# A change to a kernel

A Trainium2 kernel in raw Bass. Each change is traced through the code before it is run; then its result is given, and at the end why.

## The inputs

From the reference program:

~~~python
D_MODEL = 1024
BATCH = 1
SEQ = 1024
DEPTH = 1
DEC_BATCH = 8
DEC_SEQ = 1
PAST_LEN = 512
PAGE_SIZE = 128
N_META = 16
N_HEADS = 16
N_KV_HEADS = 4
HEAD_DIM = 64
ATTN_WIDTH = N_HEADS * HEAD_DIM
IDX_HEADS = 4
IDX_DIM = 64
TOP_K_MAX = 256
Q_BLOCK = 128
D_INNER = 2 * D_MODEL
SSD_HEAD_DIM = 64
SSD_HEADS = D_INNER // SSD_HEAD_DIM
SSD_GROUPS = 4
HEADS_PER_GROUP = SSD_HEADS // SSD_GROUPS
D_STATE = 128
CONV_W = 4
CONV_DIM = D_INNER + 2 * SSD_GROUPS * D_STATE
CHUNK = 128
D_FF = ((8 * D_MODEL // 3 + 127) // 128) * 128
EPS = 1e-6
IN_SPLITS = (ATTN_WIDTH, N_KV_HEADS * HEAD_DIM, N_KV_HEADS * HEAD_DIM, IDX_HEADS * IDX_DIM, IDX_DIM, IDX_HEADS,
             D_INNER, CONV_DIM, SSD_HEADS, D_MODEL, D_MODEL)
IN_COLS = sum(IN_SPLITS)
kernel_name = "hybrid_dsa_ssd_macaron_step"
~~~

The reference program's inputs, by name, type and shape:

~~~text
x_prompt: float32 [1, 1024, 1024]
x_sample: float32 [8, 1, 1024]
cache_k: float32 [1, 40, 128, 4, 64]
cache_v: float32 [1, 40, 128, 4, 64]
cache_kidx: float32 [1, 40, 128, 64]
state_ssm: float32 [1, 8, 32, 64, 128]
state_conv: float32 [1, 8, 3, 3072]
page_table: int32 [8, 4]
meta_tokens: float32 [16, 1024]
g_ffn1: float32 [1, 1024]
w_ffn1_gate: float32 [1, 1024, 2816]
w_ffn1_up: float32 [1, 1024, 2816]
w_ffn1_down: float32 [1, 2816, 1024]
g_mix: float32 [1, 1024]
w_in: float32 [1, 1024, 9060]
g_q: float32 [1, 64]
g_k: float32 [1, 64]
conv_w: float32 [1, 4, 3072]
conv_b: float32 [1, 3072]
dt_bias: float32 [1, 32]
a_log: float32 [1, 32]
d_skip: float32 [1, 32]
g_ssd_norm: float32 [1, 2048]
w_attn_out: float32 [1, 1024, 1024]
w_ssd_out: float32 [1, 2048, 1024]
w_o: float32 [1, 1024, 1024]
g_ffn2: float32 [1, 1024]
w_ffn2_gate: float32 [1, 1024, 2816]
w_ffn2_up: float32 [1, 1024, 2816]
w_ffn2_down: float32 [1, 2816, 1024]
~~~

## The kernel

This version passes the check below. Parts that the changes do not touch are left out, as marked.

~~~python
import functools
from contextlib import ExitStack
import concourse.bass as bass
from concourse import mybir
ALU = mybir.AluOpType
ACT = mybir.ActivationFunctionType
F32 = mybir.dt.float32
F32R = mybir.dt.float32r
BF16 = mybir.dt.bfloat16
I32 = mybir.dt.int32
U32 = mybir.dt.uint32
AX_X = mybir.AxisListType.X
P = 128
D = 1024
KD = D // P
META, SEQ, NS = 16, 1024, 8
# ... lines 17 to 21 left out
HD, NH, NKV = 64, 16, 4
# ... lines 23 to 26 left out
DI, DSTATE, SH, SG = 2048, 128, 32, 4
CONVD = DI + 2 * SG * DSTATE
# ... lines 29 to 50 left out
        self.eng, self.sem, self.n = eng, sem, 0
# ... lines 52 to 60 left out
def build(nc, A, O):
    ctx = ExitStack()
    with ctx:
        ctx.enter_context(nc.allow_non_contiguous_dma(reason="small parameter vectors"))
        def sem(name):
            return ctx.enter_context(nc.semaphore(name))
        BASE = 16512
# ... lines 68 to 187 left out
        NB = CONVD // P
        NXB = DI // P
# ... lines 190 to 193 left out
        rss = a.take("rss", [P, SG, NS])
# ... lines 195 to 230 left out
        NCH = 1 + SEQ // P
        ttok = at("ttok", [P, NCH, TF], F32, ki2_off)
# ... lines 233 to 241 left out
        bcD = nc.dram_tensor("bcD", (NS, 2 * SG * DSTATE), F32).ap()
        vnD = O["v_sample"]
        setA = ctx.enter_context(nc.psum_tensor("setA", [P, 3, 512], F32))
        setB = ctx.enter_context(nc.psum_tensor("setB", [P, 3, 512], F32))
        bankC = ctx.enter_context(nc.psum_tensor("bankC", [P, 512], F32))
        bankD = ctx.enter_context(nc.psum_tensor("bankD", [P, 512], F32))
        SETS = [setA, setB]
        CD = [bankC, bankD]
# ... lines 250 to 280 left out
        def dst_cols(slot, tile=None):
            return (wraw if tile is None else tile)[:, slot, :].rearrange("p (k n) -> p k n", k=KD)
        def load_tile(sp, n, half, slot, src, first=False):
# ... lines 284 to 287 left out
        def split_tile(pool, n, half, slot, used=None, hi=None, lo=None):
# ... lines 289 to 292 left out
            pool.tensor_tensor(dst_cols(slot, hi), dst_cols(slot), ones[:, :].unsqueeze(1).to_broadcast([P, KD, P]),
# ... lines 294 to 301 left out
        def gemm_tile(pe, n, q, slot, ready=None, free=True, between=None):
            pe.wait_ge(w_split, n + 1)
            for c, (o, w) in enumerate(CH):
# ... lines 305 to 308 left out
                for k in range(KD):
                    mm = products(pe, SETS[slot][:, c, 0:w], whi[:, slot, bass.ts(k, P)],
# ... lines 311 to 315 left out
        def gemm_pair(pe, n, q, ready, between=None):
            pe.wait_ge(w_split, n + 1)
            for c, (o, w) in enumerate(CH):
                if ready is not None:
                    pe.wait_ge(ready[0], ready[1] + c + 1)
                for j in range(2):
# ... lines 322 to 325 left out
                    for k in range(KD):
                        mm = products(pe, SETS[j][:, c, 0:w], whi[:, j, bass.ts(k, P)], wlo[:, j, bass.ts(k, P)],
# ... lines 328 to 331 left out
        def pool_consts(pool, ch):
            for t, val in ((ident, 0.0), (ones, 1.0), (blk, 0.0), (tri, 1.0), (delta8, 0.0), (hm, 0.0), (rep, 1.0),
                           (eps, EPS)):
                ch.run(pool.memset(t[tuple(slice(None) for _ in t.shape)], val))
# ... lines 336 to 350 left out
        for h in range(2):
            hs = slice(h * HD, (h + 1) * HD)
            PARAMS.append((gq[hs, :], A["g_q"][0].rearrange("(p a) -> p a", a=1)))
            PARAMS.append((gk[hs, :], A["g_k"][0].rearrange("(p a) -> p a", a=1)))
# ... lines 355 to 365 left out
        def act_rows(act):
# ... lines 367 to 371 left out
            for i, (dst, _, r0, n) in enumerate(ROWS):
                act.activation(dst[:, :], setB[:, 0, r0:r0 + n], ACT.Identity).then_inc(g1_loaded if i == 0 else rows_evac, 1)
            for h in range(2):
                hs = slice(h * HD, (h + 1) * HD)
                act.activation(dsk[hs, :], skips[hs, :].rearrange("p (k h) -> p k h", h=2)[:, :, h], ACT.Identity)\
                    .then_inc(rows_evac, 1)
            act.activation(cw[:, :, :], setB[:, 1, 0:NTAPS].rearrange("p (j k) -> p k j", j=4), ACT.Identity)\
# ... lines 379 to 403 left out
        def act_round(act, r, c):
            o, w = CH[c]
            for half in range(2):
                ks = slice(4 * half, 4 * half + 4)
                act.wait_ge(hf_done, 6 * r + 2 * c + half + 1)
                act.activation(hhi[:, ks, o:o + w], hf[:, ks, o:o + w], ACT.Identity).then_inc(hr_done, 1)
# ... lines 410 to 435 left out
        def dve_low(v, r, c):
            o, w = CH[c]
            for half in range(2):
                ks = slice(4 * half, 4 * half + 4)
# ... lines 440 to 561 left out
        def dve_down(v, f, i):
            for m in range(KD):
                for c, (o, w) in enumerate(CH):
                    u = 3 * m + c
                    v.wait_ge(down_done, i * 24 + (f * 24 * NI + u + 1))
                    v.scalar_tensor_tensor(X[:, m, o:o + w], CD[u % 2][:, 0:w], 0.5, X[:, m, o:o + w],
                                           ALU.mult, ALU.add).then_inc(down_evac, 1)
        def dve_ffn(v, f, ch):
# ... lines 570 to 576 left out
            for c, (o, w) in enumerate(CH):
                for m in range(KD):
# ... lines 579 to 584 left out
                    v.scalar_tensor_tensor(X[:, m, o:o + w], CD[u % 2][:, 0:w], 0.5, X[:, m, o:o + w],
                                           ALU.mult, ALU.add).then_inc(down_evac, 1)
# ... lines 587 to 629 left out
        def act_dt_store(act):
# ... lines 631 to 636 left out
            act.dma_start(tokD[META:L, :].rearrange("(c p) f -> p c f", p=P), ttok[:, 1:NCH, :]).then_inc(acs_stored, 16)
        def pe_dt_tokens(pe):
            pe.wait_ge(acs_ready, 1)
            pe.wait_ge(tok_evac, NT + 1)
            for c in range(NCH):
# ... lines 642 to 645 left out
                if c in (4, NCH - 1):
                    mm.then_inc(tt_done, 1)
        def dve_dt(v, ch):
            v.wait_ge(gemm_evac[1], 3 * ORD_IN + 3)
            v.tensor_scalar(dtT[:, :], dtT[:, :], dtb[:, 0:1], None, ALU.add).then_inc(dt_step, 1)
# ... lines 651 to 653 left out
            v.tensor_scalar(dl[:, :], dt_t[:, :], 1.0, None, ALU.add).then_inc(dt_step, 1)
            v.wait_ge(dt_step, 3)
            ch.run(v.tensor_scalar(de[:, :], dt_t[:, :], 1.0, -1.0, ALU.add, ALU.add))
            ch.run(v.tensor_scalar(dn[:, :], de[:, :], 0.0, None, ALU.is_equal))
            ch.run(v.tensor_tensor(de[:, :], de[:, :], dn[:, :], ALU.add))
            v.wait_ge(dt_exp, 3)
            ch.run(v.tensor_tensor(dl[:, :], dl[:, :], dn[:, :], ALU.add))
# ... lines 661 to 663 left out
            ch.run(v.scalar_tensor_tensor(dtT[:, :], dtT[:, :], 0.0, dl[:, :], ALU.max, ALU.add))
# ... lines 665 to 667 left out
            for c in range(NCH):
                o, w = tok0(c)
                ch.step(v.tensor_tensor_scan(acsT[:, o:o + w], de[:, o:o + w], dn[:, o:o + w], 0.0, ALU.mult, ALU.add))
            v.tensor_copy(acsT[:, L:T], dn[:, L:T]).then_inc(acs_ready, 1)
        def dve_dt_tokens(v):
            v.wait_ge(tt_done, 2)
            v.tensor_copy(ttok[:, 0:5, 0:2 * SH], bankC[:, 0:320].rearrange("p (c f) -> p c f", f=64)).then_inc(tt_evac, 1)
            v.tensor_copy(ttok[:, 5:NCH, 0:2 * SH], bankD[:, 0:(NCH - 5) * 64].rearrange("p (c f) -> p c f", f=64))\
# ... lines 676 to 721 left out
        def pe_in(pe):
# ... lines 723 to 740 left out
            def index_scores(slot):
                for u in range(*IDX_SLOT[slot]):
                    t, h, o = IDX_UNITS[u]
                    pe.wait_ge(*((idx_relu, u - 1) if u >= 2 else (nrt_done, NU - 1 + u)))
                    hs = slice((h % 2) * HD, (h % 2) * HD + HD)
                    qn, n = QROWS[t], min(512, WID[t] - o)
                    pe.matmul(CD[u % 2][0:qn, 0:n], qiT[hs, h // 2, t * P:t * P + qn], ki2[hs, o:o + n],
# ... lines 748 to 768 left out
        def act_in(act):
# ... lines 770 to 772 left out
            def head_square(u, j, c):
# ... lines 774 to 778 left out
                act.activation(nsq[:, u % 2, 0:w], SETS[j % 2][:, c, 0:w], ACT.Square).then_inc(nsq_done, 1)
# ... lines 780 to 798 left out
            for j, (dst, k) in enumerate(HEADS):
# ... lines 800 to 802 left out
                for c, (o, w) in enumerate(CH):
# ... lines 804 to 807 left out
                    act.activation(flat(dst, k)[0:rows, o:o + w], SETS[j % 2][0:rows, c, 0:w], ACT.Identity)\
# ... lines 809 to 826 left out
            for j in range(2):
                for c, (o, w) in enumerate(CH):
                    act.wait_ge(gemm_done[j], 3 * (ORD_IN + 8) + c + 1)
                    act.activation(spill2[:, j, o:o + w], SETS[j][:, c, 0:w], ACT.Silu).then_inc(gemm_evac[j], 1)
# ... lines 831 to 841 left out
            def raw(b):
# ... lines 843 to 846 left out
                for c, (o, w) in enumerate(CH):
                    act.wait_ge(gemm_done[j], 3 * (q + i) + c + 1)
                    if c == 2:
                        act.activation(rtail[:, b, :], SETS[j][:, c, w - 24:w], ACT.Identity)
                    act.activation(xraw[:, j, 4 + o:4 + o + w], SETS[j][:, c, 0:w], ACT.Identity)\
                        .then_inc(gemm_evac[j], 1)
                act.wait_ge(gemm_evac[j], 3 * (q + i) + 3)
                act.activation(cv[:, j, 0:L], xraw[:, j, 1:1 + L], ACT.Identity, scale=cw[:, b, 0:1],
# ... lines 855 to 872 left out
        def spill_tile_pair(act, dst, func, q, m, i):
            for j in range(2):
                act.wait_ge(slot_out[j], m * 16)
                for c, (o, w) in enumerate(CH):
                    act.wait_ge(gemm_done[j], q * 3 + c + 1)
                    act.activation(spill[:, j, o:o + w], SETS[j][:, c, 0:w], func).then_inc(gemm_evac[j], 1)
                act.wait_ge(gemm_evac[j], q * 3 + 3)
                act.dma_start(dst[bass.ds(i * 256 + j * P, P), :], spill[:, j, :]).then_inc(slot_out[j], 16)
        def dve_in(v, ch):
# ... lines 882 to 916 left out
            for u, (t, h, o) in enumerate(IDX_UNITS):
# ... lines 918 to 922 left out
                else:
                    v.wait_ge(idx_acc, u)
                    v.scalar_tensor_tensor(dst, relu[0:qn, u % 2, 0:n], wi9[0:qn, t, h:h + 1], dst,
                                           ALU.mult, ALU.add).then_inc(idx_acc, 1)
# ... lines 927 to 958 left out
            def conv(b):
# ... lines 960 to 962 left out
                for tap in range(1, 4):
                    if tap > 1:
                        v.wait_ge(conv_step, 2 * b + tap - 1)
                    ins = v.scalar_tensor_tensor(out, xraw[:, j, 1 + tap:1 + tap + L], cw[:, b, tap:tap + 1], out,
                                                 ALU.mult, ALU.add)
# ... lines 968 to 979 left out
        GW = DI // SG
        HG = SH // SG
        GB = GW // P
# ... lines 983 to 1030 left out
        hs_ = a.take("hs", [P, 2, NXB, DSTATE])
        smb = a.take("smb", [P, 2, NXB, NS])
        bx = at("bx", [P, 2, NXB, DSTATE], F32, R1 + XB)
        bcb = at("bcb", [P, 2, 2 * SG * DSTATE], F32, WHI + 8192)
        hT = at("hT", [P, DI], F32, mboff)
        diag = at("diag", [P, NXB, P], F32, kidxg_off)
# ... lines 1037 to 1045 left out
        KEYS = [(i, slice(0, P)) for i in range(2 * NKV)] + [(i, slice(P, L)) for i in range(2 * NKV)]
        def query_high(act, t):
            qn = QROWS[t]
            for h in range(2):
                hs = slice(h * HD, h * HD + HD)
                if t >= 2:
                    act.wait_ge(s_done, NH * (t - 1))
                act.activation(query_tile(hs, t, h), qT[hs, :, t * P:t * P + qn], ACT.Identity).then_inc(qs_hi, 1)
        def key_high(act, i, part):
            i, cs = KEYS[i + 2 * NKV * part]
            kv, h = i // 2, i % 2
            act.activation(k2hi[h * HD:h * HD + HD, kv, cs], kT[kv % 2 * HD:kv % 2 * HD + HD, kv // 2, cs],
                           ACT.Identity).then_inc(k2_hi, 1)
# ... lines 1059 to 1123 left out
        def pool_attn(pool, ch):
            def query_low(t):
                qn = QROWS[t]
                for h in range(2):
                    hs, other = slice(h * HD, h * HD + HD), slice((1 - h) * HD, (1 - h) * HD + HD)
                    pool.wait_ge(qs_hi, 2 * t + h + 1)
                    pool.tensor_tensor(query_tile(other, t, h), qT[hs, :, t * P:t * P + qn],
                                       query_tile(hs, t, h).bitcast(F32), ALU.subtract).then_inc(qs_ready, 1)
                    pool.wait_ge(qs_ready, 2 * t + h + 1)
            def taps():
# ... lines 1134 to 1138 left out
                for j, x_ in enumerate(srcs):
                    dst = xss if j == 0 else ctmp
                    pool.tensor_tensor(dst[:, :, :], x_, cw[:, :, j:j + 1].to_broadcast([P, NB, NS]), ALU.mult)\
# ... lines 1142 to 1144 left out
                    other = cb[:, :].unsqueeze(2).to_broadcast([P, NB, NS]) if j == 0 else ctmp[:, :, :]
                    pool.tensor_tensor(xss[:, :, :], xss[:, :, :], other, ALU.add).then_inc(cs_step, 1)
                    n += 1
                    pool.wait_ge(cs_step, n)
            def heads(x):
                return x.rearrange("p (g k) n -> p g k n", g=SG)
            def by_group(row, s):
                return bcb[:, s, row * SG * DSTATE:(row + 1) * SG * DSTATE].rearrange("p (g n) -> p g n", g=SG)\
                    .unsqueeze(2).to_broadcast([P, SG, GB, DSTATE])
            def sample_state(b):
                s = b % 2
                pool.wait_ge(h0_loaded[s], 16 * (b // 2) + 16)
                ch.step(pool.tensor_tensor(hs_[:, s, :, :], hs_[:, s, :, :],
                                           smb[:, 1, :, b:b + 1].to_broadcast([P, NXB, DSTATE]), ALU.mult))
# ... lines 1159 to 1161 left out
                ch.run(pool.tensor_tensor(heads(bx[:, s, :, :]), by_group(0, s),
                                          smb[:, 0, :, b].rearrange("p (g k) -> p g k", g=SG).unsqueeze(3)
                                          .to_broadcast([P, SG, GB, DSTATE]), ALU.mult))
                pool.tensor_tensor(hs_[:, s, :, :], hs_[:, s, :, :], bx[:, s, :, :], ALU.add).then_inc(hn_ready, 1)
# ... lines 1166 to 1182 left out
            dskb = dsk[:, :].unsqueeze(2).to_broadcast([P, NXB, NS])
            pool.wait_ge(ys_red, NS)
            ch.run(pool.tensor_tensor(ysr[:, :, :], xss[:, 0:NXB, :], dskb, ALU.mult))
            ch.run(pool.tensor_tensor(ys[:, :, :], ys[:, :, :], ysr[:, :, :], ALU.add))
# ... lines 1187 to 1190 left out
            pool.memset(hT[:, :], 0.0).then_inc(hT_zero, 1)
            pool.wait_ge(s_idx, NS)
            pool.tensor_tensor(diag[:, :, :], ident[:, :].unsqueeze(1).to_broadcast([P, NXB, P]),
                               dsk[:, :].unsqueeze(2).to_broadcast([P, NXB, P]), ALU.mult).then_inc(hT_zero, 1)
# ... lines 1195 to 1197 left out
        def pe_attn(pe):
# ... lines 1199 to 1210 left out
            def scores(u):
# ... lines 1212 to 1222 left out
                for i in range((min(WID[t], FULL) + 511) // 512):
                    n = min(512, WID[t] - 512 * i)
                    for k2 in (k2hi, k2lo):
                        mm = pe.matmul(SETS[u % 2][:, i, 0:n], query(u), k2[:, kv_of(u), 512 * i:512 * i + n],
# ... lines 1227 to 1243 left out
            def values(u):
# ... lines 1245 to 1254 left out
                for b in range(nb):
                    kn = min(P, WID[t] - b * P)
                    mm = pe.matmul(SETS[u % 2][:, 2, 256:256 + HD], ptT[0:kn, u % 2, b, :],
# ... lines 1258 to 1326 left out
            for b in range(NB):
                mm = pe.transpose(SETS[b // 12][0:24, b % 12 // 4, b % 4 * P:(b % 4 + 1) * P], rtail[:, b, :], ident[:, :])
# ... lines 1329 to 1351 left out
            for pg in range(PAGES):
                mm = pe.transpose(bankC[:, pg * P:(pg + 1) * P], ps_[:, pg * P:(pg + 1) * P], ident[:, :])
# ... lines 1354 to 1369 left out
        def act_attn(act):
            act.wait_ge(mb_ready, NT - 2)
            act.wait_ge(tail_done, 1)
            for i in range(2):
                act.activation(csT[:, 12 * i:12 * i + 12, :], CD[i][:, 0:288].rearrange("p (b c) -> p b c", c=24),
                               ACT.Identity).then_inc(tail_evac, 1)
            def outputs(t):
                for half in range(2):
                    act.wait_ge(ot_done, 2 * t + half + 1)
                    if t < NT - 1:
                        act.activation(qT[:, 4 * half:4 * half + 4, t * P:(t + 1) * P],
                                       CD[half][:, :].rearrange("p (k q) -> p k q", q=P), ACT.Identity).then_inc(ot_evac, 1)
                    else:
                        act.activation(qT[:, 4 * half:4 * half + 4, FULL:L],
                                       CD[half][:, 0:P].rearrange("p (g q) -> p g q", q=QP)[:, :, 0:LAST], ACT.Identity)\
# ... lines 1385 to 1397 left out
            for u, (t, pos) in enumerate(AU):
# ... lines 1399 to 1407 left out
                act.activation(ptT[:, u % 2, 0:nb, :], bankC[:, 0:nb * P].rearrange("p (b q) -> p b q", q=P), ACT.Identity)\
# ... lines 1409 to 1428 left out
            for t in range(NT + 1):
# ... lines 1430 to 1432 left out
                act.activation(dst, CD[t % 2][0:w, 0:256], ACT.Identity).then_inc(kt_evac, 1)
            act.wait_ge(tail_done, 2)
            for i in range(2):
                act.activation(tailtok[i][:, :], SETS[i][0:24, :, :].rearrange("p a b -> p (a b)"), ACT.Identity)\
                    .then_inc(tail_evac, 1)
            act.wait_ge(tail_evac, 5)
            for i in range(2):
                cs_ = slice(i * HC, (i + 1) * HC)
                act.dma_start(O["conv_prompt"][0, 0][:, cs_], tailtok[i][LAST - 3:LAST, :]).then_inc(tail_saved, 16)
                act.dma_start(O["conv_sample"][0, :, 2][:, cs_], tailtok[i][LAST:24, :]).then_inc(tail_saved, 16)
            for u in range(2 * NS):
# ... lines 1444 to 1447 left out
                act.activation(kgT[:, b % 2, c, :], CD[u % 2][:, :], ACT.Identity).then_inc(s_kTe, 1)
# ... lines 1449 to 1453 left out
        def dve_attn(v, ch):
            for j in range(2):
                v.wait_ge(slot_out[j], CONV_OUT0)
            def mask(u):
# ... lines 1458 to 1463 left out
                if t == NT - 1:
# ... lines 1465 to 1470 left out
                    v.tensor_tensor_reduce(smx[:, s, FULL:L], stail[:, pos, :], mb8[:, FULL:L], -(HD ** -0.5), 3e38,
                                           ALU.add, ALU.min, low).then_inc(tl_evac, 1)
                    v.wait_ge(tl_evac, pos + 2)
                v.wait_ge(s_done, u + 1)
                v.tensor_tensor_reduce(smx[:, s, 0:w], SETS[s][:, :, :].rearrange("p a b -> p (a b)")[:, 0:w],
                                       bias, -(HD ** -0.5), low, ALU.add, ALU.min, nmax[:, s:s + 1]).then_inc(s_masked, 1)
            def result(u):
# ... lines 1478 to 1486 left out
                v.tensor_scalar(otok[:, t % 2, col:col + HD], SETS[u % 2][:, 2, 256:256 + HD],
# ... lines 1488 to 1496 left out
            def key_low(i, part):
                i, cs = KEYS[i + 2 * NKV * part]
                kv, h = i // 2, i % 2
                hs = slice(kv % 2 * HD, kv % 2 * HD + HD)
                v.wait_ge(k2_hi, 2 * NKV * part + 2 * kv + 2)
                v.tensor_tensor(k2lo[h * HD:h * HD + HD, kv, cs], kT[hs, kv // 2, cs], k2hi[hs, kv, cs].bitcast(F32),
                                ALU.subtract).then_inc(k2_ready, 1)
            def sample_sum(b):
                v.wait_ge(ys_done, b + 1)
                v.tensor_reduce(ys[:, :, b], bx[:, b % 2, :, :], AX_X, ALU.add).then_inc(ys_red, 1)
# ... lines 1507 to 1541 left out
            for h in range(4):
                hs = slice((h % 2) * HD, (h % 2) * HD + HD)
                ch.step(v.tensor_tensor(qz[:, :, h * NS:(h + 1) * NS], delta8[hs, :, :],
                                        qis[hs, h // 2, :].unsqueeze(1).to_broadcast([HD, NS, NS]), ALU.mult))
# ... lines 1546 to 1549 left out
            for b in range(NS):
                for c in range(2):
                    r0 = b * NH + c * 8
                    ins = v.tensor_tensor(qzz[:, 2 * b + c, r0:r0 + 8].rearrange("p (g h) -> p g h", h=2),
                                          qT[:, 4 * c:4 * c + 4, L + b:L + b + 1].to_broadcast([P, 4, 2]),
                                          hm[:, :].unsqueeze(1).to_broadcast([P, 4, 2]), ALU.mult)
            ins.then_inc(s_rdy, 1)
            v.wait_ge(ys_ss, 1)
            v.tensor_reduce(rss[:, :, :], setB[:, 2, 384:512].rearrange("p (g k b) -> p g b k", g=SG, b=NS), AX_X,
                            ALU.add).then_inc(ys_ss, 1)
            for b in range(NS):
# ... lines 1561 to 1564 left out
                if b == 1:
                    v.tensor_tensor(wrow[:, :].rearrange("p (h b) -> p h b", h=4),
                                    ident[0:NS, 0:NS].unsqueeze(1).to_broadcast([NS, 4, NS]),
                                    kis[:, HD:68].unsqueeze(2).to_broadcast([NS, 4, NS]), ALU.mult).then_inc(s_rdy, 1)
# ... lines 1569 to 1584 left out
            ch.step(v.tensor_scalar(ss_[:, 0:PAST], setB[:, 0, :], -(HD ** -0.5), None, ALU.mult))
            ch.run(v.tensor_scalar(ss_[:, PAST:PAST + 1], setB[:, 1, 0:1], -(HD ** -0.5), None, ALU.mult))
            v.tensor_reduce(smn[:, 0:1], ss_[:, 0:PAST + 1], AX_X, ALU.min).then_inc(s_sc, 1)
            v.wait_ge(s_relu, 3)
            v.tensor_copy(pown[:, :], ps_[:, PAST:PAST + 1].to_broadcast([P, NS])).then_inc(s_exp, 1)
            ch.run(v.reciprocal(smn[:, 2:3], smn[:, 1:2]))
            v.wait_ge(s_pT, 1)
            v.wait_ge(s_zero, 1)
            for c in range(2):
                v.tensor_copy(ptZ[:, 2 * c:2 * c + 2, PW:].rearrange("p g (b r) -> p g b r", r=P)[:, :, :, 0:NH],
                              bankC[:, c * 256:(c + 1) * 256].rearrange("p (g b r) -> p g b r", g=2, r=NH)).then_inc(s_pTe, 1)
            v.wait_ge(s_pT, 2)
            v.tensor_tensor(pnZ[:, :], bankD[0:NS, 0:P], rep[:, :], ALU.mult).then_inc(s_pTe, 1)
            v.wait_ge(s_pv, 1)
            v.tensor_scalar(osum[:, :], setA[:, 0, 0:256], smn[:, 2:3], None, ALU.mult).then_inc(s_pTe, 1)
            v.wait_ge(s_pv, 2)
            for c in range(2):
                for hf in range(2):
                    hs = slice(hf * HD, hf * HD + HD)
                    ch.step(v.tensor_copy(qT[hs, 4 * c:4 * c + 4, L:T],
                                          setA[hs, 1, c * P:(c + 1) * P]
                                          .rearrange("p (b j h) -> p j b h", b=NS, h=2)[:, 4 * c:4 * c + 4, :, hf]))
            phase_over(v, 0)
        ABC0 = BASE + 32768
        xc = [at("xc0", [P, NB, P], F32, ABC0 + SH * P * 4), at("xc1", [P, NB, P], F32, BASE + SH * P * 4)]
        abc = [at("abc0", [P, SH, P], F32, ABC0), at("abc1", [P, SH, P], F32, BASE)]
        zc = at("zc", [P, 2, NXB, P], F32, mboff + DI * 4)
        sums = at("sums", [P, SG, T], F32, mboff + DI * 4 + 2 * NXB * P * 4)
        es = at("es", [P, 2, HG, P], F32, WHI)
        ce = at("ce", [P, 2, HG, P], F32, WHI + 2 * HG * P * 4)
        a = Region(AR, dtT_off - 1024 - AR)
        xdt = a.take("xdt", [P, 2, GW])
        xw = a.take("xw", [P, 2, GW])
        btok = a.take("btok", [P, 2, P])
        cbm = a.take("cbm", [P, 2, P])
        ysq = a.take("ysq", [P, 2, GB, P])
        tc = a.take("tc", [P, 2, TF])
        ed = a.take("ed", [P, 2, SH])
        cd = a.take("cd", [P, 2, SH])
        z_loaded = [sem("z_loaded0"), sem("z_loaded1")]
        chunk_loaded = [sem("chunk_loaded0"), sem("chunk_loaded1")]
        (front_done, seg_ready, seg_exp, ce_exp, ce_ready, xdt_ready, m_ready, xw_ready, y_done, st_done,
         hc_done, h_added, y2_ready, ysq_ready, ssq_done, ssq_copied, small_ready, small_exp, root_done,
         rstd_ready, rss_in) = (sem("ssd_" + n) for n in (
# ... lines 1629 to 1635 stand in the diff
            with eng.Fori(0, (NCH - 3) // 2) as i:
                step(i * 2 + 2, 0, i + 1, i * 2 + 3)
                step(i * 2 + 3, 1, i + 1, i * 2 + 4)
            step(NCH - 1, 0, NCH // 2, None)
        def wait_u(eng, s, c, g, back):
            if isinstance(c, int) and 4 * c + g + 1 - back <= 0:
                return
            eng.wait_ge(s, c * 4 + (g + 1 - back))
        def following(c, g, nxt):
            return (c, g + 1) if g < SG - 1 else (None if nxt is None else (nxt, 0))
        def before(c, g, back):
            if g >= back:
                return c, g - back
            if isinstance(c, int) and c == 0:
                return None
            return c - 1, g - back + SG
        def width(c):
            return META if isinstance(c, int) and c == 0 else P
        def slot_of(c, g, slot):
            return slot if g < SG - 1 else 1 - slot
        def sp_ssd(sp):
            def load_in(c, slot):
                o, w = tok0(c)
                ts = bass.ds(o, w)
                sp.dma_start(abc[slot][:, :, 0:w], acsD[:, ts].partition_broadcast(P)).then_inc(chunk_loaded[slot], 16)
                sp.dma_start(xc[slot][:, :, 0:w], xcD.rearrange("(b p) t -> p b t", p=P)[:, :, ts])\
                    .then_inc(chunk_loaded[slot], 16)
            def load_tok(c, slot):
                o, w = tok0(c)
                sp.dma_start(tc[0:w, slot, :], tokD[bass.ds(o, w), :]).then_inc(chunk_loaded[slot], 16)
            def load_z(c, slot):
                o, w = tok0(c)
                sp.dma_start(zc[:, slot, :, 0:w], zD.rearrange("(b p) t -> p b t", p=P)[:, :, bass.ds(o, w)])\
                    .then_inc(z_loaded[slot], 16)
            def store_rows(c, slot):
                o, w = tok0(c)
                sp.dma_start(sD.rearrange("(b p) t -> p b t", p=P)[:, :, bass.ds(o, w)], zc[:, slot, :, 0:w])\
                    .then_inc(slot_out[slot], 16)
            def turn(c, slot, used, nxt):
                sp.wait_ge(y2_ready, c * SG + SG)
                if nxt is not None:
                    load_in(nxt, slot)
                    load_tok(nxt, slot)
                store_rows(c, slot)
                if nxt is not None:
                    sp.wait_ge(ysq_ready, c * SG + SG)
                    sp.wait_ge(slot_out[slot], used * 16 + (SSD_OUT1 + 16))
                    load_z(nxt, slot)
            sp.wait_ge(s_sc, 2 * NS)
            load_in(0, 0)
            phase_over(sp, 0)
            load_tok(0, 0)
            load_z(0, 0)
            load_in(1, 1)
            load_tok(1, 1)
            load_z(1, 1)
            sp.wait_ge(ysr_ready, 1)
            sp.dma_start(sD.rearrange("(b p) t -> p b t", p=P)[:, :, L:T], ys[:, :, :]).then_inc(bc_stored, 16)
            load_ao(sp, 0)
            load_ao(sp, 1)
            turn(0, 0, 0, 2)
            with sp.Fori(0, (NCH - 3) // 2) as i:
                turn(i * 2 + 1, 1, i, i * 2 + 3)
                turn(i * 2 + 2, 0, i + 1, i * 2 + 4)
            turn(NCH - 2, 1, 0, None)
            turn(NCH - 1, 0, 0, None)
            load_ao(sp, 2)
        part_hi = sem("part_hi")
        part_ready = sem("part_ready")
        rs23 = at("rs23", [P, 2, T], F32, AR + 2 * XB)
        fin_st = at("fin_st", [P, NXB // 4, 4, P], F32, mboff + DI * 4 + NXB * P * 4)
        def load_ao(sp, m):
            ao = A["w_attn_out"][0].rearrange("(c h g p) n -> c h p g n", c=2, h=2, g=4)
            sp.wait_ge(w_split, TILE_AO + m - 1)
            for c in range(2):
                for h in range(2):
                    sp.dma_start(wraw[h * HD:(h + 1) * HD, m % 2, c * 512:(c + 1) * 512]
                                 .rearrange("p (g n) -> p g n", g=4), ao[c, h][:, :, m * P:(m + 1) * P])\
                        .then_inc(raw_loaded[m % 2], 16)
        def store_state(sp, m):
            sp.wait_ge(fin_evac, m + 1)
            sp.dma_start(O["ssm_prompt"][0, 0].rearrange("e p n -> (e p) n")[m * 512:(m + 1) * 512, :]
                         .rearrange("(b q) n -> q b n", q=P), fin_st[:, m, :, :]).then_inc(slot_out[0], 16)
        def pe_ssd(pe):
            def front(c, g, slot, used):
                w, s = width(c), g % 2
# ... lines 1722 to 1727 stand in the diff
                    mm = pe.transpose(SETS[s][0:w, 2, m * P:(m + 1) * P], xc[slot][:, GB * g + m, 0:w], ident[:, :])
                mm.then_inc(front_done, 1)
            def ssq(c, g):
                w, s = width(c), g % 2
                wait_u(pe, ysq_ready, c, g, 0)
                wait_u(pe, ssq_copied, c, g, 1)
                for m in range(GB):
                    mm = pe.matmul(bankD[:, 0:w], ones[:, :], ysq[:, s, m, 0:w], start=m == 0, stop=m == GB - 1)
                mm.then_inc(ssq_done, 1)
            def step(c, slot, used, nxt):
                w = width(c)
                for g in range(SG):
                    s = g % 2
                    n = following(c, g, nxt)
                    if n is not None:
                        front(n[0], n[1], slot_of(c, g, slot), used if g < SG - 1 or slot == 0 else used + 1)
                    two = before(c, g, 2)
                    if two is not None:
                        ssq(*two)
                    wait_u(pe, m_ready, c, g, 0)
                    wait_u(pe, ce_ready, c, g, 0)
                    wait_u(pe, h_added, c, g, SG)
# ... lines 1750 to 1759 stand in the diff
                            mm = pe.matmul(out, hT[:, (HG * g + e) * HD:(HG * g + e + 1) * HD], ce[:, s, e, 0:w],
# ... lines 1761 to 1766 stand in the diff
            front(0, 0, 0, 0)
            over_chunks(pe, step)
            ssq(NCH - 1, SG - 2)
            pe.wait_ge(y2_ready, 4 * NCH - 1)
            pe.wait_ge(h_added, 4 * NCH - 1)
            gemm_tile(pe, TILE_AO, ORD_AO, 0, ready=(part_ready, 0))
            ssq(NCH - 1, SG - 1)
            pe.wait_ge(y2_ready, 4 * NCH)
            pe.wait_ge(h_added, 4 * NCH)
            gemm_tile(pe, TILE_AO + 1, ORD_AO, 1)
            def final_state(m):
                if m == 1:
                    pe.wait_ge(ssq_copied, 4 * NCH)
                if m >= 2:
                    pe.wait_ge(fin_evac, m - 1)
                for k in range(4):
                    mm = pe.transpose(CD[m % 2][:, k * P:(k + 1) * P], hT[:, (4 * m + k) * P:(4 * m + k + 1) * P],
                                      ident[:, :])
                mm.then_inc(fin_done, 1)
            final_state(0)
            final_state(1)
            gemm_tile(pe, TILE_AO + 2, ORD_AO + 1, 0)
            final_state(2)
            final_state(3)
        def act_ssd(act):
            def exps(c, g, slot, used):
                w, s = width(c), g % 2
                hs = slice(HG * g, HG * g + HG)
                if g == 0:
                    act.wait_ge(chunk_loaded[slot], used * 48 + 48)
                    act.activation(cd[:, slot, :], abc[slot][:, :, w - 1], ACT.Exp)
                    act.wait_ge(small_ready, c + 1)
                    act.activation(ed[0:w, slot, :], ed[0:w, slot, :], ACT.Exp).then_inc(small_exp, 1)
                wait_u(act, y_done, c, g, 2)
                act.activation(ce[:, s, :, 0:w], abc[slot][:, hs, 0:w], ACT.Exp).then_inc(ce_exp, 1)
                wait_u(act, seg_ready, c, g, 0)
                for e in range(HG):
# ... lines 1804 to 1809 stand in the diff
                wait_u(act, ssq_done, c, g, 2)
                act.activation(ysq[:, s, :, 0:w], zc[:, slot, GB * g:GB * g + GB, 0:w], ACT.Square)\
                    .then_inc(ysq_ready, 1)
            def ssq_copy(c, g, slot):
                w = width(c)
                wait_u(act, ssq_done, c, g, 0)
                o, _ = tok0(c)
                act.activation(sums[:, g, o:o + w], bankD[:, 0:w], ACT.Identity).then_inc(ssq_copied, 1)
            def step(c, slot, used, nxt):
                w = width(c)
                for g in range(SG):
                    s = g % 2
                    n = following(c, g, nxt)
                    if n is not None:
                        exps(n[0], n[1], slot_of(c, g, slot), used if g < SG - 1 or slot == 0 else used + 1)
                    two, one = before(c, g, 2), before(c, g, 1)
                    if two is not None:
                        ssq_copy(*two, slot if g >= 2 else 1 - slot)
                    if one is not None:
                        square(*one, slot if g >= 1 else 1 - slot)
                    if n is not None and nxt is None and g >= 1:
                        part_high(g - 1, 4 * NCH - 4)
            def part_high(c, ys):
                o, w = CH[c]
                act.wait_ge(y_done, ys)
                act.activation(hhi[:, :, o:o + w], qT[:, :, o:o + w], ACT.Identity).then_inc(part_hi, 1)
            act.activation(sums[:, :, L:T], rss[:, :, :], ACT.Identity).then_inc(rss_in, 1)
            exps(0, 0, 0, 0)
            for c in range(NCH):
                step(c, c % 2, c // 2, c + 1 if c < NCH - 1 else None)
            part_high(2, 4 * NCH)
            ssq_copy(NCH - 1, SG - 2, 0)
            square(NCH - 1, SG - 1, 0)
            ssq_copy(NCH - 1, SG - 1, 0)
            act.wait_ge(ssq_copied, 4 * NCH)
            act.wait_ge(rss_in, 1)
            for h, dst in enumerate((sums[:, 0:2, :], rs23[:, :, :])):
                act.activation(dst, sums[:, 2 * h:2 * h + 2, :], ACT.Sqrt, bias=eps[:, 0:1], scale=1.0 / GW)\
                    .then_inc(root_done, 1)
        def pool_ssd(pool, ch):
            def scaled(c, g, slot):
                w, s = width(c), g % 2
                hs = slice(HG * g, HG * g + HG)
                wait_u(pool, ce_exp, c, g, 0)
                pool.tensor_tensor(ce[:, s, :, 0:w], ce[:, s, :, 0:w],
                                   xc[slot][:, NXB + SG + g, 0:w].unsqueeze(1).to_broadcast([P, HG, w]), ALU.mult)\
                    .then_inc(ce_ready, 1)
                wait_u(pool, xdt_ready, c, g, 0)
                if g == 0:
                    pool.wait_ge(small_exp, c + 1)
                wait_u(pool, st_done, c, g, 2)
                pool.tensor_tensor(xw[0:w, s, :].rearrange("p (e q) -> p e q", e=HG),
                                   xdt[0:w, s, :].rearrange("p (e q) -> p e q", e=HG),
                                   ed[0:w, slot, hs].unsqueeze(2).to_broadcast([w, HG, HD]), ALU.mult)\
                    .then_inc(xw_ready, 1)
            def step(c, slot, used, nxt):
                for g in range(SG):
                    n = following(c, g, nxt)
                    if n is not None:
# ... lines 1869 to 1878 stand in the diff
        def dve_ssd(v, ch):
            def seg(c, g, slot, used):
                w, s = width(c), g % 2
                if g == 0:
                    v.wait_ge(chunk_loaded[slot], used * 48 + 48)
                    v.tensor_tensor(ed[0:w, slot, :], abc[slot][0:w, :, w - 1], tc[0:w, slot, SH:2 * SH],
                                    ALU.subtract).then_inc(small_ready, 1)
                wait_u(v, y_done, c, g, 2)
                hs = slice(HG * g, HG * g + HG)
                v.tensor_tensor(es[0:w, s, :, 0:w], abc[slot][0:w, hs, 0:w],
                                tc[0:w, slot, SH + HG * g:SH + HG * g + HG].unsqueeze(2).to_broadcast([w, HG, w]), ALU.min)\
                    .then_inc(seg_ready, 1)
                wait_u(v, front_done, c, g, 0)
# ... lines 1892 to 1898 stand in the diff
                                tc[0:w, slot, HG * g:HG * g + HG].unsqueeze(2).to_broadcast([w, HG, HD]), ALU.mult)\
                    .then_inc(xdt_ready, 1)
            def weights(c, g, slot):
                w, s = width(c), g % 2
                wait_u(v, seg_exp, c, g, 0)
                wait_u(v, xdt_ready, c, g, 0)
                v.tensor_tensor(es[0:w, s, :, 0:w], es[0:w, s, :, 0:w],
                                cbm[0:w, s, 0:w].unsqueeze(1).to_broadcast([w, HG, w]), ALU.mult).then_inc(m_ready, 1)
            def gate(c, g, slot, used):
                w, s = width(c), g % 2
                wait_u(v, y_done, c, g, 0)
                if g == 0:
                    v.wait_ge(z_loaded[slot], used * 16 + 16)
# ... lines 1912 to 1922 stand in the diff
                    ns = slot_of(c, g, slot)
                    if n is not None:
                        seg(n[0], n[1], ns, used if g < SG - 1 or slot == 0 else used + 1)
# ... lines 1926 to 1932 stand in the diff
            seg(0, 0, 0, 0)
            weights(0, 0, 0)
            over_chunks(v, step)
            gate(NCH - 1, SG - 1, 0, NCH // 2)
            v.wait_ge(ce_exp, SG * NCH)
            v.wait_ge(ce_ready, SG * NCH)
            v.wait_ge(seg_ready, SG * NCH)
            for c, (o, w) in enumerate(CH):
                v.wait_ge(part_hi, c + 1)
# ... lines 1942 to 1948 stand in the diff
                    v.wait_ge(fin_done, m + 1)
                    v.tensor_copy(fin_st[:, m, :, :], CD[m % 2][:, :].rearrange("p (b n) -> p b n", n=P))\
                        .then_inc(fin_evac, 1)
                v.wait_ge(root_done, h + 1)
                v.reciprocal(t_, t_).then_inc(rstd_ready, 1)
        mixed = at("mixed", [P, KD, T], F32, R1)
        a = Region(AR, AEND - AR)
        sraw = a.take("sraw", [P, KD, T])
        acc = a.take("acc", [P, KD, T])
        gates = a.take("gates", [P, 3, 2, 352])
        xre = at("xre", [P, KD, T], F32, AR)
        yout = at("yout", [P, 2, D], F32, AR)
        sraw_loaded = sem("sraw_loaded")
        rows_ready = sem("rows_ready")
        gates_loaded = [sem(f"gates_loaded{c}") for c in range(3)]
        mix_ready = sem("mix_ready")
        y_T, y_evac = sem("y_T"), [sem("y_evac_dve"), sem("y_evac_act")]
        PART_ORD = [ORD_AO, ORD_SO, ORD_SO + 4, ORD_WO]
        def load_residual(sp, k):
            sp.dma_start(xre[:, k, :], xD[k * P:(k + 1) * P, :]).then_inc(sraw_loaded, 16)
        def sp_tail(sp):
            so = A["w_ssd_out"][0]
            load_ao(sp, 3)
            store_state(sp, 0)
            store_state(sp, 1)
            load_ao(sp, 4)
            store_state(sp, 2)
            store_state(sp, 3)
            load_ao(sp, 5)
            sp.wait_ge(bc_stored, 16 * (NB - NXB + 1))
            for i in range(2):
                sp.wait_ge(slot_out[i], Y_OUT0[i])
            sp.dma_start(sraw[:, :, :], sD[0:D, :].rearrange("(k p) t -> p k t", p=P)).then_inc(sraw_loaded, 16)
            load_ao(sp, 6)
            load_ao(sp, 7)
            for m in range(KD):
                load_tile(sp, TILE_SO + m, 0, m % 2, col_tile(so[0:D, :], m * P))
                if m == 1:
                    sp.wait_ge(part_ready, 6)
                    sp.dma_start(sraw[:, :, :], sD[D:2 * D, :].rearrange("(k p) t -> p k t", p=P)).then_inc(sraw_loaded, 16)
            for m in range(KD):
                load_tile(sp, TILE_SO + KD + m, 0, m % 2, col_tile(so[D:2 * D, :], m * P))
                if m == 1:
                    sp.wait_ge(part_ready, 9)
# ... lines 1993 to 2018 left out
        def pe_tail(pe):
# ... lines 2020 to 2030 left out
            for t in range(NT):
# ... lines 2032 to 2035 left out
                for k in range(KD):
                    mm = pe.transpose(SETS[t % 2][0:w, k // 4, k % 4 * P:(k % 4 + 1) * P], X[:, k, o:o + w], ident[:, :])
                mm.then_inc(y_T, 1)
        def act_high(act, s, src, c):
# ... lines 2040 to 2045 left out
            act.activation(hhi[:, :, o:o + w], src[:, :, o:o + w], ACT.Identity).then_inc(part_hi, 1)
        def dve_rows(v, s):
# ... lines 2048 to 2050 left out
            for c, (o, w) in enumerate(CH):
                for k in range(KD):
                    b = KD * (s - 1) + k
                    ins = v.scalar_tensor_tensor(sraw[:, k, o:o + w], sraw[:, k, o:o + w], gssd[:, b:b + 1],
                                                 r[:, k // GB, o:o + w], ALU.mult, ALU.mult)
# ... lines 2056 to 2061 left out
        def act_tail(act):
# ... lines 2063 to 2068 left out
            def evac(dst, s, i, c):
                o, w = CH[c]
                act.wait_ge(gemm_done[i % 2], 3 * (PART_ORD[s] + i // 2) + c + 1)
                act.activation(dst[:, i, o:o + w], SETS[i % 2][:, c, 0:w], ACT.Identity).then_inc(gemm_evac[i % 2], 1)
# ... lines 2073 to 2089 left out
        def y_copy(eng, half):
            for t in range(NT):
# ... lines 2092 to 2096 left out
                dst, src = yout[0:w, s, half * 512:(half + 1) * 512], SETS[s][0:w, half, :]
                ins = eng.tensor_copy(dst, src) if half == 0 else eng.activation(dst, src, ACT.Identity)
                ins.then_inc(y_evac[half], 1)
        def dve_tail(v, ch):
# ... lines 2101 to 2104 left out
            def mix(m, c):
                s = m % 2
                o, w = CH[c]
                cs = slice(o, o + w)
# ... lines 2109 to 2111 left out
                v.tensor_tensor(acc[:, m, cs], acc[:, m, cs], SETS[s][:, c, 0:w], ALU.add).then_inc(gemm_evac[s], 1)
                v.wait_ge(gemm_evac[s], 3 * (PART_ORD[2] + m // 2) + c + 1)
                ch.run(v.tensor_tensor(acc[:, m, cs], acc[:, m, cs], gates[:, c, 1, 0:w], ALU.mult))
                v.tensor_tensor(mixed[:, m, cs], mixed[:, m, cs], acc[:, m, cs], ALU.add).then_inc(mix_ready, 1)
# ... lines 2116 to 2122 left out
            def residual(m, c):
                o, w = CH[c]
                v.wait_ge(gemm_done[m % 2], 3 * (ORD_WO + m // 2) + c + 1)
                v.tensor_tensor(X[:, m, o:o + w], xre[:, m, o:o + w], SETS[m % 2][:, c, 0:w], ALU.add)\
# ... lines 2127 to 2244 left out
~~~

## The check

Each version is built for the chip and then run in the instruction-level simulator with its race detector on. The run must end, and the outputs must be finite and agree with the reference within bounds. A version can fail by a data race, a semaphore race, a deadlock, NaN or inf, wrong values, a read of memory that it has not written, or a refusal by the build. The simulator fills memory that was never written with NaN and refuses most reads of bytes that still belong to an earlier tile.

## Change 1, to the kernel above

~~~diff
--- before.py
+++ after.py
@@ -1629,7 +1629,9 @@
              "front", "seg", "seg_exp", "ce_exp", "ce", "xdt", "m", "xw", "y", "state", "h_decayed", "h_added",
              "y2", "ysq", "ssq", "ssq_copied", "small", "small_exp", "root", "rstd", "sample_sums"))
         Y_OUT0 = [SSD_OUT1 + 16 * (NCH // 2 + 1 + NXB // 4), SSD_OUT1 + 16 * (NCH // 2)]
+        btok_ready = sem("ssd_btok")
         fin_done, fin_evac = sem("state_T"), sem("state_T_evac")
+        HPOOL = HG // 2
         def over_chunks(eng, step):
             step(0, 0, 0, 1)
             step(1, 1, 0, 2)
@@ -1722,6 +1724,7 @@
                 if g == 0:
                     pe.wait_ge(chunk_loaded[slot], used * 48 + 48)
                 wait_u(pe, xdt_ready, c, g, 1)
+                wait_u(pe, btok_ready, c, g, 1)
                 pe.matmul(bankC[0:w, 0:w], xc[slot][:, NXB + g, 0:w], xc[slot][:, NXB + SG + g, 0:w], start=True, stop=True)
                 pe.transpose(bankC[0:w, P:2 * P], xc[slot][:, NXB + g, 0:w], ident[:, :])
                 for m in range(GB):
@@ -1750,10 +1753,9 @@
                     wait_u(pe, y2_ready, c, g, 2)
                     for e in range(HG):
                         m = e // 2
-                        if e % 2 == 0:
-                            pe.matmul(SETS[s][:, 0, m * P:m * P + w], diag[:, GB * g + m, :], xc[slot][:, GB * g + m, 0:w],
-                                      start=True, stop=False)
-                        out = SETS[s][(e % 2) * HD:(e % 2 + 1) * HD, 0, m * P:m * P + w]
+                        hs = slice((e % 2) * HD, (e % 2 + 1) * HD)
+                        out = SETS[s][hs, 0, m * P:m * P + w]
+                        pe.matmul(out, diag[:, GB * g + m, hs], xc[slot][:, GB * g + m, 0:w], start=True, stop=False)
                         head = isinstance(c, int) and c == 0
                         mm = pe.matmul(out, xdt[0:w, s, e * HD:(e + 1) * HD], es[0:w, s, e, 0:w], start=False, stop=head)
                         if not head:
@@ -1761,6 +1763,7 @@
                                            start=False, stop=True)
                     mm.then_inc(y_done, 1)
                     wait_u(pe, xw_ready, c, g, 0)
+                    wait_u(pe, btok_ready, c, g, 0)
                     wait_u(pe, h_added, c, g, 2)
                     pe.matmul(SETS[s][:, 1, :], btok[0:w, s, :], xw[0:w, s, :], start=True, stop=True).then_inc(st_done, 1)
             pe.wait_ge(hT_zero, 2)
@@ -1804,6 +1807,8 @@
                     h = 2 * SH + HG * g + e
                     ins = act.activation(es[0:w, s, e, 0:w], es[0:w, s, e, 0:w], ACT.Exp, bias=tc[0:w, slot, h:h + 1])
                 ins.then_inc(seg_exp, 1)
+                wait_u(act, xdt_ready, c, g, 0)
+                act.activation(btok[0:w, s, :], bankC[0:w, P:2 * P], ACT.Identity).then_inc(btok_ready, 1)
             def square(c, g, slot):
                 w, s = width(c), g % 2
                 wait_u(act, y2_ready, c, g, 0)
@@ -1869,10 +1874,10 @@
                         scaled(n[0], n[1], slot_of(c, g, slot))
                     if nxt is None and g == SG - 1:
                         split_tile(pool, TILE_AO, raw_count(TILE_AO) + 3, 0, (y_done, 4 * NCH - 1))
-                    hh_ = hT[:, g * GW:(g + 1) * GW].rearrange("p (e q) -> p e q", e=HG)
+                    hh_ = hT[:, g * GW:g * GW + HPOOL * HD].rearrange("p (e q) -> p e q", e=HPOOL)
                     wait_u(pool, y_done, c, g, 0)
-                    pool.tensor_tensor(hh_, hh_, cd[:, slot, HG * g:HG * g + HG].unsqueeze(2).to_broadcast([P, HG, HD]),
-                                       ALU.mult).then_inc(hc_done, 1)
+                    pool.tensor_tensor(hh_, hh_, cd[:, slot, HG * g:HG * g + HPOOL].unsqueeze(2)
+                                       .to_broadcast([P, HPOOL, HD]), ALU.mult).then_inc(hc_done, 1)
             scaled(0, 0, 0)
             over_chunks(pool, step)
             split_tile(pool, TILE_AO + 1, raw_count(TILE_AO + 1) + 3, 1, (y_done, 4 * NCH))
@@ -1892,7 +1897,6 @@
                 wait_u(v, m_ready, c, g, 2)
                 wait_u(v, xw_ready, c, g, 2)
                 wait_u(v, st_done, c, g, 2)
-                v.tensor_copy(btok[0:w, s, :], bankC[0:w, P:2 * P])
                 v.tensor_tensor(cbm[0:w, s, 0:w], bankC[0:w, 0:w], tri[0:w, 0:w], ALU.mult)
                 v.tensor_tensor(xdt[0:w, s, :].rearrange("p (e q) -> p e q", e=HG),
                                 SETS[s][0:w, 2, :].rearrange("p (e q) -> p e q", e=HG),
@@ -1912,11 +1916,16 @@
                 bs = slice(GB * g, GB * g + GB)
                 v.tensor_tensor(zc[:, slot, bs, 0:w], SETS[s][:, 0, :].rearrange("p (b t) -> p b t", t=P)[:, :, 0:w],
                                 zc[:, slot, bs, 0:w], ALU.mult).then_inc(y2_ready, 1)
-            def state(c, g):
+            def state(c, g, slot):
                 wait_u(v, st_done, c, g, 0)
+                v.wait_ge(small_exp, c + 1)
+                for e in range(HPOOL, HG):
+                    hs = slice(g * GW + e * HD, g * GW + (e + 1) * HD)
+                    v.scalar_tensor_tensor(hT[:, hs], hT[:, hs], cd[:, slot, HG * g + e:HG * g + e + 1],
+                                           SETS[g % 2][:, 1, e * HD:(e + 1) * HD], ALU.mult, ALU.add)
                 wait_u(v, hc_done, c, g, 0)
-                hs = slice(g * GW, (g + 1) * GW)
-                v.tensor_tensor(hT[:, hs], hT[:, hs], SETS[g % 2][:, 1, :], ALU.add).then_inc(h_added, 1)
+                hs = slice(g * GW, g * GW + HPOOL * HD)
+                v.tensor_tensor(hT[:, hs], hT[:, hs], SETS[g % 2][:, 1, 0:HPOOL * HD], ALU.add).then_inc(h_added, 1)
             def step(c, slot, used, nxt):
                 for g in range(SG):
                     n = following(c, g, nxt)
@@ -1926,7 +1935,7 @@
                     one = before(c, g, 1)
                     if one is not None:
                         gate(*one, slot if g else 1 - slot, used if g or slot == 1 else used - 1)
-                        state(*one)
+                        state(*one, slot if g else 1 - slot)
                     if n is not None:
                         weights(n[0], n[1], ns)
             v.wait_ge(hT_zero, 1)
@@ -1942,7 +1951,7 @@
                 v.tensor_tensor(hlo[:, :, o:o + w], qT[:, :, o:o + w], hhi[:, :, o:o + w].bitcast(F32),
                                 ALU.subtract).then_inc(part_ready, 1)
                 if c == 0:
-                    state(NCH - 1, SG - 1)
+                    state(NCH - 1, SG - 1, 0)
             v.wait_ge(slot_out[1], Y_OUT0[1])
             for h, t_ in enumerate((sums[:, 0:2, :], rs23[:, :, :])):
                 for m in (2 * h, 2 * h + 1):
~~~

### Trace

1. The hunks in order.
- H1: new semaphore `btok_ready`; `HPOOL = HG // 2` = 4 (HG = 8, GW = 512, GB = 4, NCH = 9).
- H2: `front` on TensorE also waits on `btok_ready` with back 1 before it writes `bankC`.
- H3: the `diag` matmul becomes one per head: 64 partitions `hs` of `SETS[s][:, 0]`, `lhsT` = `diag[:, GB*g+m, hs]`, `start=True`.
- H4: the state matmul waits on `btok_ready` with back 0.
- H5: ScalarE copies `bankC[0:w, P:2P]` to `btok[0:w, s]` at the end of `exps`, after `xdt_ready`.
- H6: GpSimd decays only heads 0..3 of each group in `hT`, reading four columns of `cd`.
- H7: the VectorE `btok` copy is removed.
- H8: `state` updates heads 4..7 by `scalar_tensor_tensor` with a `cd` pointer scalar; the add with `h_added` covers heads 0..3.
- H9, H10: the callers pass `slot`.

2. Counts of `btok_ready`, with u = 4c+g from 0 to 35. `exps(0,0)` and one `exps(n)` per step give 36 increments; `exps(u)` brings it to u+1. `front(u)` waits for u: skipped at u=0, 17 at u=17, 35 at u=35. The state matmul of u waits for u+1, at most 36. All increments come from ScalarE, whose queue the Trainium skill ("PSUM — Partial Sum Buffer") calls strict FIFO. Each value has one producer.

3. Is there a cycle? The copy of u needs `xdt_ready` ≥ u+1 from `seg(u)`. That needs `front(u)`, which needs copy u-1 and `xdt(u-1)`, plus `st_done`, `m_ready`, `xw_ready` of u-2. ScalarE runs exps(u), ssq_copy(u-3), square(u-2) in its step u-1. TensorE's step u-1 runs front(u), ssq(u-3), y(u-1), state(u-1). `ssq(u-3)` needs square(u-3) and ssq_copy(u-4), both issued right after copy u-1, which `front(u)` has already awaited. VectorE's `seg(u)` follows weights(u-1), which needs `seg_exp` of u-1, incremented before copy u-1. Every wait points to an earlier unit, so the graph is acyclic.

4. `bankC` under H2, H5, H7. `front(u)` writes it. VectorE reads it in `cbm` after `front_done`, and the next VectorE instruction increments `xdt_ready`. ScalarE reads only after `xdt_ready` ≥ u+1, so the two readers do not overlap in the bank. `front(u+1)` waits on `xdt_ready` and `btok_ready` ≥ u+1 before it overwrites. Producer to ScalarE is ordered through `front_done` then `xdt_ready`. The bank has one user at a time.

5. `btok[s]` reuse. Copy u overwrites what state matmul u-2 read. `wait_u(v, st_done, c, g, 2)` stays in `seg` ahead of the `xdt` instruction, and ScalarE waits on that `xdt_ready`. H7 removed no wait. The read side is closed by H4. ScalarE may read PSUM and write fp32 SBUF.

6. H3 and the written-bits. The same skill page says a start matmul clears the bits of the whole bank on the quadrants it writes, and leaves the data. e=0: partitions 0-63, columns 0..w, start, two accumulations, stop. e=1: partitions 64-127, same columns, other quadrants. e=2: partitions 0-63, columns 128..128+w; its start clears the bits of head 0, whose group is finished. e=7 ends the same way. Matmuls run in program order, so no open group is cleared. Values: `out[j] = dsk[hs0+j]·xc[hs0+j]`, since `diag[p,k,q] = ident[p,q]·dsk[p,k]`. K = 128, M = 64, output starts at partition 0 or 64, a legal column position with operands at partition 0. The sum equals the old one.

7. `hT` heads 4..7 under H8. TensorE's y(u) reads `hT` of group g. `state(u)` waits on `st_done` ≥ u+1, and the state matmul follows the y matmuls in order; `gate(u)`, just before, also waits on `y_done`. The next reader y(u+4) waits `h_added` ≥ u+1, incremented by the last VectorE instruction of `state`. GpSimd touches columns g·512..+256, VectorE's new writes g·512+256..+512, disjoint. The update of u+4 follows `st_done(u+4)`, hence y(u+4), hence `h_added(u)`. One PSUM input, SBUF pointer scalar at partition 0: legal. `SETS[s][:,1]` is rewritten by u+2 only after `h_added` back 2.

8. Slot argument and first read of `cd`. In step (c, 0), `one` = (c-1, 3) and slot is 1-slot: at c=1, 0; at c=2, 1. The tail call has c=8, slot 0. All match c%2. `cd[:, slot]` is written in `exps(c,0)` without an increment; the later `ed` activation increments `small_exp` to c+1, and `state` waits for c+1. The read after write is covered.

9. Overwrite of `cd`. Is VectorE's read of `cd[:, c%2]` in `state(c,3)` ordered before `exps(c+2,0)` writes the same slot? That write follows only `act.wait_ge(chunk_loaded[slot], used*48+48)` and earlier ScalarE waits. Let U = 4c+3. The load of chunk c+2 is issued after `sp.wait_ge(y2_ready, c*SG+SG)`, that is gate(U), which VectorE issues before state(U). This edge does not cover it. `exps(c+2,0)` is unit U+5, in ScalarE step U+4. Before it stand exps(U+4) with `seg_ready` ≥ U+5 and the new `xdt_ready` ≥ U+5, and square(U+2) with `y2_ready` ≥ U+3. VectorE issues state(U) in step U+1, gate(U+2) in step U+3 and seg(U+4) in step U+3. Both are later on the strict FIFO queue. There is also a semaphore path: exps(U+4) waits `y_done` ≥ U+3, so y(U+2) is done; it follows state matmul U+1, which waited `h_added` ≥ U only, one short. The path through `xdt(U+4)` closes the gap: `seg(U+4)` waits `st_done` ≥ U+3, state matmul U+2 waited `h_added` ≥ U+1, which is state(U). With c=0: U=3, `h_added` ≥ 4, `st_done` ≥ 6, `xdt_ready` ≥ 8, then the write for chunk 2. With c=6: 28, 30, 32, chunk 8. The overwrite is ordered.

10. GpSimd's narrower `cd` read. `hc_done(U)` precedes the add of state(U), so the chain of step 9 orders it too. `hc_done` still counts once per unit.

11. Neighbours of the added instructions. On ScalarE the copy follows the `es` exps and precedes ssq_copy; they share no bytes. On VectorE the four updates and the add write disjoint columns of `hT` and read disjoint columns of one bank after `st_done`; gate reads bank 0 of the set, TensorE's `front(u+2)` writes bank 2. Chunk 0: `hT` is zeroed and `v.wait_ge(hT_zero, 1)` stands first; 0·cd + PSUM is finite. Tail: `final_state(0)` overwrites `bankC` after state matmul 35, which waited `btok_ready` ≥ 36, and after `h_added` ≥ 36. No space is added beyond one semaphore; the total count is in lines left out.

12. Weighing. No step ends in a fault. The arithmetic is h·cd + update as before. The riskiest new accesses are ScalarE's read of `bankC`, closed by `wait_u(act, xdt_ready, c, g, 0)` and `wait_u(pe, btok_ready, c, g, 1)`, and VectorE's read of `cd`, closed through `h_added`, `st_done` and `xdt_ready`. Several edges rest on an increment carried by a later instruction of the same engine. The forecast is a pass.

Verdict before the run: it passes the check (chance of passing: 85 in 100).

### Result

The version passed the check. It also gave the right result on a Trainium2 chip.

## Why change 1 passed

A near version failed with a data race:

~~~text
PsumBankConflict: PSUM bank conflict (core 0): Activation READ(bankC) and the earlier DVE READ(bankC) both use PSUM bank 6, partitions 0-31, and nothing orders them: the earlier instruction is DVE instruction #1963 and engine Activation is only synchronized with DVE instructions through #1961.
Prior Instruction I-19553 : DVE TensorTensor wait:S[ssd_front]>=1 out=[dt.float32@cbm_185_set:[[256, 16], [1, 16]]] in=[dt.float32@bankC_set:[[512, 16], [1, 16]], dt.float32@tri_58_set:[[128, 16], [1, 16]]] op=AluOpType.mult 
[cut]
~~~

From that version to this one:

~~~diff
--- before.py
+++ after.py
@@ -1803,7 +1803,4 @@
                 wait_u(act, y_done, c, g, 2)
                 act.activation(ce[:, s, :, 0:w], abc[slot][:, hs, 0:w], ACT.Exp).then_inc(ce_exp, 1)
-                wait_u(act, front_done, c, g, 0)
-                wait_u(act, st_done, c, g, 2)
-                act.activation(btok[0:w, s, :], bankC[0:w, P:2 * P], ACT.Identity).then_inc(btok_ready, 1)
                 wait_u(act, seg_ready, c, g, 0)
                 for e in range(HG):
@@ -1811,4 +1808,6 @@
                     ins = act.activation(es[0:w, s, e, 0:w], es[0:w, s, e, 0:w], ACT.Exp, bias=tc[0:w, slot, h:h + 1])
                 ins.then_inc(seg_exp, 1)
+                wait_u(act, xdt_ready, c, g, 0)
+                act.activation(btok[0:w, s, :], bankC[0:w, P:2 * P], ACT.Identity).then_inc(btok_ready, 1)
             def square(c, g, slot):
                 w, s = width(c), g % 2
~~~

The place most likely to break was `bankC`, once the `btok` copy moved from VectorE to ScalarE. `front` fills one bank with two results: VectorE reads `bankC[0:w, 0:w]` for `cbm`, ScalarE reads `bankC[0:w, P:2 * P]` for `btok`. The deciding rule is in the Trainium skill, "PSUM — Partial Sum Buffer": two engines on one bank and quadrant collide, read against read included, even on disjoint columns. The message applies the same rule.

The near version placed the copy behind `wait_u(act, front_done, c, g, 0)` and `st_done` back 2. `front_done` releases both readers together. The message names that pair: Activation READ(bankC) against I-19553, the VectorE `cbm` multiply over 16 columns, the first unit, where `w` = META = 16. ScalarE was synchronized through #1961; the read is #1963. Before this change the `btok` copy was a VectorE instruction, so one engine did both reads.

The passing version waits `wait_u(act, xdt_ready, c, g, 0)`. The `xdt` instruction that increments it follows `cbm` on VectorE, so ScalarE enters the bank after VectorE has left it. That wait also carries `st_done` back 2 from `seg`, which protects `btok[s]`. `wait_u(pe, btok_ready, c, g, 1)` keeps the next `front` out until the copy ends.

The trace in hindsight. Step 4 decided it: it treated the two readers of `bankC` as the risk and closed it with the `xdt_ready` wait, the line the near version lacked. Two sentences of the trace were too broad, without harm to the verdict. Step 3 says that every wait points to an earlier unit, but waits with back 0, such as `wait_u(act, xdt_ready, c, g, 0)` and `wait_u(pe, btok_ready, c, g, 0)`, point to the same unit; there the order is `front`, `xdt`, copy, state matmul, so no cycle arises. Step 6 gives each head two accumulations, but in chunk 0 `stop=head` ends the group after one. The counts of steps 2 and 9 recount correctly: 36 increments; 4, 6, 8 at c=0; 28, 30, 32 at c=6. Step 11 rested on left-out lines for the semaphore total; the build accepted it. The doubt in step 12 about increments carried by a later instruction of the same engine is settled for the checker, which accepted those edges; the chip run also gave the right result.

To carry over. When a PSUM read moves to another engine, list every engine that touches that bank and quadrant and find a wait that orders each pair, read against read and disjoint columns included. Waiting on the producer's semaphore alone releases both readers at once.
